# A change to a kernel

A Trainium2 kernel in raw Bass. Each change is traced through the code before it is run; then its result is given, and at the end why.

## The inputs

From the reference program:

~~~python
D_MODEL = 2048
BATCH = 1
SEQ = 256
DEPTH = 1
DEC_BATCH = 8
DEC_SEQ = 1
PAST_LEN = 2048
PAGE_SIZE = 128
HEAD_DIM = 128
HEADS_PER_GROUP = 4
ATT_GROUPS = ((128, 1), (512, 4), (2048, 16))
N_ATT_GROUPS = len(ATT_GROUPS)
N_ATT_HEADS = N_ATT_GROUPS * HEADS_PER_GROUP
ATT_WIDTH = N_ATT_HEADS * HEAD_DIM
ATT_OUT_WIDTH = HEADS_PER_GROUP * HEAD_DIM
ATT_SCALE = HEAD_DIM ** -0.5
ROPE_THETA = 10000.0
QBLOCK = 128
SSM_WIDTH = D_MODEL // 2
SSM_GROUP = 16
SSM_GROUPS = SSM_WIDTH // SSM_GROUP
SSM_STATE = 64
D_FF = ((8 * D_MODEL // 3 + 127) // 128) * 128
IN_WIDTH = 3 * ATT_WIDTH + SSM_WIDTH + 2 * D_MODEL
RMS_EPS = 1e-6
kernel_name = "dilated_attn_s5_gated_macaron_step"
~~~

The reference program's inputs, by name, type and shape:

~~~text
x_prompt: float32 [1, 256, 2048]
x_sample: float32 [8, 1, 2048]
cache_kv_w128: float32 [1, 8, 2, 128, 4, 128]
cache_kv_w512: float32 [1, 8, 2, 512, 4, 128]
cache_kv_w2048: float32 [1, 8, 2, 2048, 4, 128]
state_ssm_re: float32 [1, 8, 64, 64]
state_ssm_im: float32 [1, 8, 64, 64]
ffn1_norm: float32 [1, 2048]
ffn1_w_gate: float32 [1, 2048, 5504]
ffn1_w_up: float32 [1, 2048, 5504]
ffn1_w_down: float32 [1, 5504, 2048]
mix_norm: float32 [1, 2048]
w_in: float32 [1, 2048, 9728]
q_norm: float32 [1, 12, 128]
k_norm: float32 [1, 12, 128]
ssm_lambda_re: float32 [1, 64, 64]
ssm_lambda_im: float32 [1, 64, 64]
ssm_log_dt: float32 [1, 64]
ssm_b_re: float32 [1, 64, 64, 16]
ssm_b_im: float32 [1, 64, 64, 16]
ssm_c_re: float32 [1, 64, 16, 64]
ssm_c_im: float32 [1, 64, 16, 64]
ssm_d: float32 [1, 1024]
glu_w: float32 [1, 1024, 1024]
glu_b: float32 [1, 1024]
w_attn_branch: float32 [1, 512, 2048]
w_ssm_branch: float32 [1, 1024, 2048]
w_out: float32 [1, 2048, 2048]
ffn2_norm: float32 [1, 2048]
ffn2_w_gate: float32 [1, 2048, 5504]
ffn2_w_up: float32 [1, 2048, 5504]
ffn2_w_down: float32 [1, 5504, 2048]
~~~

## The kernel

This version passes the check below. Parts that the changes do not touch are left out, as marked.

~~~python
import numpy as np
import concourse.bass as bass
from concourse import mybir
D = 2048
P = 128
KD = D // P
NT = 256
NS = 8
T = NT + NS
FF = 5504
HD = 128
NSLOT = 4
GROUPS = ((128, 1), (512, 4), (2048, 16))
NG = len(GROUPS)
NH = NG * NSLOT
BACK = 128
SW = 1024
SC = SW // P
NTILE = 32
STEP = 4
NB = NT // STEP
# ... lines 22 to 34 left out
MIX_PHASES = [("u", 4, 4, 1), ("q", 6, 4, 1), ("k", 6, 4, 1), ("v", 6, 4, 1), ("gates_a", 8, 4, 1),
              ("gates_b", 4, 8, 2), ("attn_branch", 2, 4, 4), ("glu", 2, 4, 2), ("ssm_branch", 4, 4, 2),
# ... lines 37 to 42 left out
LAST = ORDER[-1][0]
VEC_LOADS = (("ffn1_norm", 0, 16), ("mix_norm", 16, 16), ("ffn2_norm", 32, 16), ("q_norm", 48, 12),
             ("k_norm", 60, 12), ("glu_b", 72, 8))
V_NORM, V_HEAD, V_GLU, NV = (0, 16, 32), 48, 72, 80
# ... lines 47 to 53 stand in the diff
    past = 2048
    pos = np.concatenate([np.arange(NT), np.full(NS, past)]).astype(np.float32)
    inv = np.power(np.float32(10000.0), -np.arange(HD // 2, dtype=np.float32) * np.float32(2.0 / HD))
# ... lines 57 to 60 left out
    for first, width, base in ((0, P, C_MASK0), (P, NT, C_MASK1)):
        q, k = np.arange(first, first + P)[:, None], np.arange(width)[None, :]
        for g, (_, dil) in enumerate(GROUPS):
# ... lines 64 to 68 left out
        self.name, self.iters, self.slabs, self.groups = name, iters, slabs, groups
# ... lines 70 to 78 left out
    for name, iters, slabs, groups in ORDER:
# ... lines 80 to 86 left out
def below(n, limit):
    return isinstance(n, int) and n < limit
def loop(eng, ph, body, peel=0, tail=0):
    if ph.iters - peel - tail == 1:
        peel = ph.iters - tail
    for i in range(peel):
        body(i)
    if ph.iters - tail > peel:
        with eng.Fori(peel, ph.iters - tail) as i:
            body(i)
    for i in range(ph.iters - tail, ph.iters):
        body(i)
# ... lines 99 to 105 left out
def build_layer(nc, A, O):
    f32, f32r = mybir.dt.float32, mybir.dt.float32r
    ALU, ACT, AX = mybir.AluOpType, mybir.ActivationFunctionType, mybir.AxisListType
    PH, TOTAL = plan()
# ... lines 110 to 112 left out
        at = top[0]
# ... lines 114 to 127 left out
    CH = 4 * KD * T
# ... lines 129 to 133 left out
    ident, mean_w, head_w, ones = (tile(n, [P, P]) for n in ("ident", "mean_w", "head_w", "ones"))
# ... lines 135 to 137 left out
    RX = region(CH)
    x_t = tile("x_t", [P, KD, T], f32, RX)
    u4, att_v, qb1 = tiles(RX, CH, ("u4", [P, NTILE, NS + NB + NS]),
                           ("att_v", [P, NSLOT, T]),
                           ("qb1", [P, NSLOT * HD]))
# ... lines 143 to 153 left out
    RT = region(5 * 8 * T)
# ... lines 155 to 159 left out
    att_hi, att_lo = tiles(RT + 8 * T, 32 * T, ("att_hi", [P, NSLOT, T], f32r), ("att_lo", [P, NSLOT, T], f32r))
# ... lines 161 to 168 left out
    RM = region(QKV)
    qk, v_tok = tiles(RM, QKV, ("qk", [P, 2 * NH, T]),
                      ("v_tok", [P, 2, NH * HD]))
    tab0, tab1, z_out, d_tmp, z_in, xs, p_tmp, sv = tiles(
        RM, QKV, ("tab0", [P, TB]), ("tab1", [P, TB]), ("z_out", [P, 2, 4 * NB]), ("d_tmp", [P, 2, 4 * NB]), ("z_in", [P, 2, 4 * NB]),
        ("xs", [P, 2, 4, NS + 1 + NB]), ("p_tmp", [P, 2, 4 * NB]), ("sv", [P, 2, 4 * NB]))
    tab = [tab0, tab1]
# ... lines 176 to 181 left out
    RV = RR + RRN - 6 * 2048
    vu = [tile(f"vu{k}", [P, NSLOT * HD], f32, RV + 2048 * k) for k in range(6)]
# ... lines 184 to 190 left out
    vec_rows, prm_rows, log_dt, x0_rows = tiles(RM, 4096, ("vec_rows", [P, P]), ("prm_rows", [P, P]), ("log_dt", [P, 2]),
                                                ("x0_rows", [P, 2, 2, P]))
    BASE2 = 4 * (2 * NTILE * NB + NTILE * NB + 2 * NTILE * NB // 2)
    pre, bb_t, ca5, kbig, ca_tmp, im_tmp, c_cur, c_t, b_tmp, d_mask = tiles(
# ... lines 195 to 197 left out
    x0_t = tile("x0_t", [P, 2, NS, NTILE])
    s_new = tile("s_new", [P, 2, NTILE, NS])
# ... lines 200 to 204 left out
    pt_dec = tile("pt_dec", [P, NG, NS * NSLOT])
# ... lines 206 to 209 left out
    pb = nc.alloc_psum_tensor("pb", [P, 4, 512], f32)
    ssm_tab = nc.dram_tensor("ssm_tab", [SC, P, TB], f32).ap()
    q_dram = nc.dram_tensor("q_dram", [NG * NS, NSLOT * HD], f32).ap()
    kv_dram = nc.dram_tensor("kv_dram", [2, NG, NS, NSLOT * HD], f32).ap()
    x_dram = nc.dram_tensor("x_dram", [P, KD * T], f32).ap()
    y_dram = nc.dram_tensor("y_dram", [2, SC, P // 2, 4 * (NS + NB)], f32).ap()
    def sems(names):
        return [nc.alloc_semaphore(n) for n in names.split()]
    slab_loaded = [nc.alloc_semaphore(f"slab_loaded{k}") for k in range(RING)]
    hi_ready, lo_ready, slab_used, evacuated = sems("hi_ready lo_ready slab_used evacuated")
    const_ready, samples_loaded, vec_loaded, vec_t, vec_ready, rows_t, x_ready = sems(
        "const_ready samples_loaded vec_loaded vec_t vec_ready rows_t x_ready")
    half_loaded, w0_hi, w0_lo, xs_t, xs_ready, xs_hi = sems("half_loaded w0_hi w0_lo xs_t xs_ready xs_hi")
    rows_loaded = [nc.alloc_semaphore(f"rows_loaded{k}") for k in range(4)]
    sq_ready, ssq_ready, ssq_zero, xhi_ready, xlo_ready = sems("sq_ready ssq_ready ssq_zero xhi_ready xlo_ready")
    mean_ready, sd_ready, rstd_ready = sems("mean_ready sd_ready rstd_ready")
    gate_ready, silu_ready, hid_ready, acthi_ready, actlo_ready = sems("gate_ready silu_ready hid_ready acthi_ready actlo_ready")
    par_loaded, dt_loaded, dt_rows, prm_t, prm_ready, dt_ready = sems("par_loaded dt_loaded dt_rows prm_t prm_ready dt_ready")
    angles_ready, trig_ready, den_ready, inv_ready, step_done = sems("angles_ready trig_ready den_ready inv_ready step_done")
# ... lines 229 to 235 stand in the diff
    heads_t, rows_ready, rows_stored, v_new_ready, samples_t, samples_ready, qk_new_ready = sems(
        "heads_t rows_ready rows_stored v_new_ready samples_t samples_ready qk_new_ready")
    ku_loaded = [nc.alloc_semaphore(f"ku_loaded{k}") for k in range(4)]
    qb_loaded = [nc.alloc_semaphore(f"qb_loaded{k}") for k in range(3)]
    vu_loaded = [nc.alloc_semaphore(f"vu_loaded{k}") for k in range(2)]
    prod_ready, sc_ready, kq_ready, ds_done, dmax_ready, dexp_ready, dec_step, diag_ready, dt_done, dec_ready = sems(
        "prod_ready sc_ready kq_ready ds_done dmax_ready dexp_ready dec_step diag_ready dt_done dec_ready")
    vs_ready, v_step, v_sum_ready, pv_done, pv_read = sems("vs_ready v_step v_sum_ready pv_done pv_read")
# ... lines 244 to 249 stand in the diff
        "y_stored yt_loaded yl_loaded gelu_ready zhi_ready zlo_ready sgl_ready shi_ready slo_ready")
    xnew_step, st_t, st_rows_ready = sems("xnew_step st_t st_rows_ready")
    att_hi_ready, att_lo_ready, sig_ready, prod_s, m_ready, x_back = sems("att_hi_ready att_lo_ready sig_ready prod_s m_ready x_back")
    yt_ready, yrow_ready, stored = sems("yt_ready yrow_ready stored")
    half_used, last_added, last_moved = sems("half_used last_added last_moved")
    def q_end(name):
        return PH[name].slab0 + PH[name].iters * PH[name].slabs
# ... lines 257 to 263 left out
    K_STORED, QK_STORED, ROWS_STORED = 48, 80, 144
    SAMPLES = NG * NS * NSLOT
    caches = [A["cache_kv_w128"][0], A["cache_kv_w512"][0], A["cache_kv_w2048"][0]]
    new_caches = [O["kv128_s"][0], O["kv512_s"][0], O["kv2048_s"][0]]
    prompt_kv = [O["kv128_p"][0, 0], O["kv512_p"][0, 0], O["kv2048_p"][0, 0]]
# ... lines 269 to 276 stand in the diff
        return ap.rearrange("p n (j i) -> p n i j", i=2)
    def in_order(ap):
        return ap.rearrange("p (i j) -> p j i", i=2)
    H0, H1 = slice(0, NT // 2), slice(NT // 2, T // 2)
    block = nc.Block()
    with block:
        @block.sync
        def _(sync):
            n_stored = [0]
            def put(ph, i, j, src, kt=KS, mt=256):
                slot, turn, n = ph.slab(i, j)
                if not below(n, RING):
                    sync.wait_ge(lo_ready, n - (RING - 1))
                dst = raw[:, slot, 0:kt, :]
                if mt == P:
                    dst = raw[:, slot, :, :].rearrange("p a (b m) -> p (a b) m", b=2)
                src = src.rearrange("(k p) m -> p k m", p=P)
# ... lines 294 to 300 left out
            def shift(g, row, rows, times=1):
                src = caches[g][:, :, bass.ds(row + 1, rows)].rearrange("b t n h d -> (b t) n (h d)")
                dst = new_caches[g][:, :, bass.ds(row, rows)].rearrange("b t n h d -> (b t) n (h d)")
# ... lines 304 to 350 left out
            for name, col0 in (("u", UOFF), ("q", 0), ("k", NH * HD), ("v", 2 * NH * HD), ("gates_a", GOFF)):
                ph = PH[name]
                for i in range(ph.iters):
                    for j in range(4):
# ... lines 355 to 369 left out
                        if 8 <= q_slab < 32:
# ... lines 371 to 377 left out
                            for g in range(2):
                                row, at = 32 * jj + 16 * g, 64 * (jj % 2) + 16 * s
                                sync.dma_start(u4[at:at + 16, 2 * (jj // 2) + g::4, col:col + width],
                                               u_t[row:row + 16, :, part * NB:part * NB + width]).then_inc(u4_loaded, 16)
                        if 0 <= v_slab - UNIT_LOAD < len(UNITS):
# ... lines 383 to 390 left out
                            dil = GROUPS[g][1]
                            src = caches[g][b, 0].rearrange("(m r) h d -> m r (h d)", r=dil)[:, 0, :]
# ... lines 393 to 398 left out
            def store_y(k):
                sync.wait_ge(y_read, k + 1)
                for p in range(2):
                    sync.dma_start(y_dram[p, bass.ds(k, 1)].rearrange("o r (a c) -> (o r) a c", a=4),
                                   u4[64 * p:64 * p + 64, bass.ds(4 * k, 4), 0:NS + NB]).then_inc(y_stored, 16)
            def load_y(half, m):
                jj, g = m // 2, m % 2
                if m == 0:
                    sync.wait_ge(y_stored, 128 * half + 128)
# ... lines 408 to 448 stand in the diff
                    if g == 3:
                        store_y(6 + i)
            loop(sync, PH["attn_branch"], attn_branch, 2)
# ... lines 452 to 457 left out
            loop(sync, PH["glu"], glu, 2)
# ... lines 459 to 474 left out
        def _(act):
            def split_hi(ph, i, j):
                slot, turn, n = ph.slab(i, j)
# ... lines 478 to 525 left out
            def store_table(i, j):
                def row(i, c0, c1):
                    return ssm_tab[bass.ds(i, 1), :, c0:c1].rearrange("o p c -> (o p) c")
                if j == 1 and not below(i, 1):
                    act.wait_ge(kbig_ready, i)
# ... lines 531 to 541 stand in the diff
                for nm in names:
                    ph = PH[nm]
# ... lines 544 to 555 left out
                    half = ph.slabs // 2
# ... lines 557 to 638 left out
            def attention(i, j):
# ... lines 640 to 648 left out
                if i % 2 == 1 and j == 1:
                    act.wait_ge(p_t, h + 1)
                    act.activation(probs_t[:, 0:8], pb[:, 0:2, :].rearrange("p a (b c) -> p (a b) c", b=4), ACT.Copy)
                    act.activation(probs_t[:, 8], pb[:, 2, 0:P], ACT.Copy).then_inc(pt_ready, 1)
                if i % 2 == 1 and j == 3:
                    act.wait_ge(att_done, h + 1)
                    act.activation(att_v[:, h, 0:NT], pb[:, 3, 0:NT], ACT.Copy).then_inc(att_read, 1)
                if i == 7 and j == 0:
                    act.wait_ge(att_read, 3)
                    act.wait_ge(sc_ready, len(UNITS))
                    act.wait_ge(prod_ready, len(UNITS))
                    act.activation(halves(att_hi[:, 0:3])[:, :, :, H0], by_parity(att_v[:, 0:3, 0:NT]), ACT.Copy).then_inc(att_hi_ready, 1)
                if i == 5 and j == 0:
# ... lines 662 to 707 stand in the diff
                act.activation(gates[:, bass.ds(c, 2), :], gates[:, bass.ds(c, 2), :], ACT.Sigmoid).then_inc(sig_ready, 1)
            def vec_load(k, sem):
                name, row, rows = VEC_LOADS[k]
                src = A[name][0]
                if len(src.shape) == 1:
                    src = src.rearrange("(r c) -> r c", c=P)
                act.dma_start(vec_rows[row:row + rows, :], src).then_inc(sem, 16)
            def more_loads(c):
# ... lines 716 to 719 left out
                if c in (3, 4):
                    for t in (2 * c - 6, 2 * c - 5):
                        for g in range(2):
                            src = A["ssm_d"][0].rearrange("(k t g c) -> t g k c", k=SC, t=4, g=2)[t, g]
                            act.dma_start(prm_rows[96 + SC * g:96 + SC * g + SC, 32 * t:32 * t + 32].rearrange("k (a c) -> k a c", a=2),
                                          src[:, None, :].to_broadcast([SC, 2, 16])).then_inc(par_loaded, 16)
                if c in (5, 6):
                    ri, name = c - 5, ("state_ssm_re", "state_ssm_im")[c - 5]
                    act.dma_start(x0_rows[:, ri], A[name][0].rearrange("(k b) (t g) s -> (b t) k (g s)", k=2, g=2)).then_inc(par_loaded, 16)
                if 3 <= c < 8:
# ... lines 730 to 736 stand in the diff
            first_hi(0)
            act.wait_ge(half_loaded, 16)
# ... lines 739 to 832 left out
        def _(dve):
# ... lines 834 to 1037 left out
            def decode(i, j):
# ... lines 1039 to 1050 left out
                if (i, j) == (6, 3):
# ... lines 1052 to 1057 left out
                    dve.tensor_tensor(att_new[:, 0], att_new[:, 0], att_new[:, 2], ALU.add).then_inc(dec_ready, 1)
            def add_values(k):
                dve.wait_ge(pv_done, k + 1)
                dve.tensor_tensor(att_v[:, :, bass.ds(NT + k, 1)], pb[:, 0, PV:PV + NSLOT, None],
                                  att_new[:, 0, bass.ds(NSLOT * k, NSLOT), None], ALU.add).then_inc(pv_read, 1)
            def read_y(k):
                y = u4[:, bass.ds(4 * k, 4), 0:YW].rearrange("p (h g) c -> p h g c", g=2)
                dve.wait_ge(xr_ready, k + 1)
                dve.wait_ge(xi_ready, k + 1)
                dve.tensor_copy(x_fin[:, :, bass.ds(4 * k, 4)], xs[:, :, :, NS + NB])
# ... lines 1068 to 1130 stand in the diff
            dve.memset(mean_w[:], 1.0 / D).then_inc(const_ready, 1)
            dve.wait_ge(vec_t, 1)
# ... lines 1133 to 1249 left out
        def _(pe):
# ... lines 1251 to 1492 left out
            def decode(i, j):
                if (i, j) == (4, 2):
# ... lines 1495 to 1499 left out
                    for g in range(NG):
                        ins = pe.matmul(pb[0:32, 3, NG * P + g:NG * P + g + 1], kq[:, g].rearrange("p b h -> p (b h)"), ones[:, 0:1],
                                        start=True, stop=True)
                    ins.then_inc(ds_done, 1)
                if (i, j) == (6, 2):
                    pe.wait_ge(diag_ready, 1)
                    pe.wait_ge(att_read, 3)
                    for g in range(NG):
                        pe.transpose(pb[:, 3, g * 32:(g + 1) * 32], dec_p[:, g * P:(g + 1) * P], ident[0:32, 0:32])
                    pe.matmul(pb[:, 3, P:P + 96], ones[0:32, :], dec_diag[:].rearrange("p a b -> p (a b)"),
# ... lines 1510 to 1528 stand in the diff
                            t = 2 * a + half
                            at, c0 = slice(64 * g, 64 * g + 64), TB_C + (2 * t + ri) * 64
# ... lines 1531 to 1569 stand in the diff
            pe.wait_ge(const_ready, 2)
            keep_warm(8)
# ... lines 1572 to 1642 left out
        def _(pool):
# ... lines 1644 to 1657 left out
            def parameters():
# ... lines 1659 to 1719 left out
                while n < NB:
                    if 2 * n == NB:
                        pool.wait_ge(slab_used, PH["down00"].slab0 + 2)
                    ur, ui = (scr[:, k, :, None].to_broadcast([P, NTILE, n]) for k in u)
                    cmul(em_tab[:, 0, :, n:2 * n], em_tab[:, 1, :, n:2 * n], em_tab[:, 0, :, 0:n], em_tab[:, 1, :, 0:n], ur, ui,
                         ctmp[:, 0, :, 0:n], ctmp[:, 1, :, 0:n])
# ... lines 1726 to 1732 stand in the diff
                step(pool.memset(kbig[:], 0.0))
                for t in range(4):
                    step(pool.tensor_copy(d_mask[32 * t:32 * t + 32, :], ident[32 * t:32 * t + 32, 32 * t:32 * t + 32]))
                return step
            def half_b(i, step):
# ... lines 1738 to 1741 left out
                for ri, (x, y, op) in enumerate((((0, 0), (1, 1), ALU.subtract), ((0, 1), (1, 0), ALU.add))):
# ... lines 1743 to 1790 left out
            def store_prompt(kv, g):
                pool.wait_ge(rows_ready, 6 * kv + 2 * g + 2)
                src = v_tok[:, :, g * 512:(g + 1) * 512] if kv else k_rows
                dst = prompt_kv[g][kv].rearrange("n h d -> n (h d)")
# ... lines 1795 to 1811 left out
            pool.dma_start(kv_dram[0].rearrange("g b (h d) -> (g b h) d", h=NSLOT), s_rows[0:SAMPLES, HD:2 * HD]).then_inc(rows_stored, 16)
            for n in range(len(UNITS)):
# ... lines 1814 to 1817 left out
            pool.dma_start(kv_dram[1].rearrange("g b (h d) -> (g b h) d", h=NSLOT), s_rows[0:SAMPLES, 2 * HD:3 * HD]).then_inc(rows_stored, 16)
            q_s = qk[:, 0:NH, NT:T].rearrange("p (g h) b -> p g b h", g=NG)
            k_s = qk[:, NH:2 * NH, NT:T].rearrange("p (g h) b -> p g b h", g=NG)
            pool.tensor_tensor(kq[:], q_s, k_s, ALU.mult).then_inc(kq_ready, 1)
# ... lines 1822 to 1837 stand in the diff
                    pool.tensor_tensor(p_tmp[:, 1], sv[:, 1], E[:, 1], ALU.mult).then_inc(zr_step, 1)
                    pool.wait_ge(zr_step, 4 * k + 2)
                    pool.tensor_tensor(z_in[:, 0], p_tmp[:, 0], p_tmp[:, 1], ALU.add).then_inc(zr_ready, 1)
                    pool.wait_ge(scan_ready, 2 * k + 2)
                    pool.tensor_tensor(p_tmp[:, 0], z_out[:, 0], E[:, 0], ALU.mult).then_inc(zr_step, 1)
# ... lines 1843 to 1852 stand in the diff
                for g in range(2):
                    row, at = 32 * jj + 16 * g, 64 * (jj // 2)
                    pool.dma_start(ys_v[row:row + 16], u4[at:at + 16, 2 * (jj % 2) + g::4, 0:NS]).then_inc(yl_loaded, 16)
            pool.wait_ge(pv_done, NS)
# ... lines 1857 to 1859 left out
            for ri, (x, y, op) in enumerate(((0, 1, ALU.subtract), (1, 0, ALU.add))):
                step(pool.tensor_tensor(tmp[0], ar, x0_t[:, x], ALU.mult))
                step(pool.tensor_tensor(tmp[1], ai, x0_t[:, y], ALU.mult))
# ... lines 1863 to 1895 left out
~~~

## The check

Each version is built for the chip and then run in the instruction-level simulator with its race detector on. The run must end, and the outputs must be finite and agree with the reference within bounds. A version can fail by a data race, a semaphore race, a deadlock, NaN or inf, wrong values, a read of memory that it has not written, or a refusal by the build. The simulator fills memory that was never written with NaN and refuses most reads of bytes that still belong to an earlier tile.

## Change 1, to the kernel above

~~~diff
--- before.py
+++ after.py
@@ -47,7 +47,7 @@
 C_COS, C_SIN, C_MASK0 = 0, T, 2 * T
 C_MASK1 = C_MASK0 + NG * P
 NC = C_MASK1 + NG * NT
-TB_B, TB_C, TB_K, TB_E, TB_M, TB = 0, 512, 1024, 1280, 1792, 2048
+TB_B, TB_K, TB_E, TB_M, TB_C, TB = 0, 512, 768, 1280, 1536, 2048
 MAGIC = 1.5 * 2.0 ** 23
 TWO_PI = (6.28125, 0.0019350051879882812, 3.0199157663e-07)
 def shape_constants():
@@ -229,7 +229,7 @@
     tab_stored, e_stored, b_loaded, pre_ready, bb_done, bbt_ready, ca_ready, ca_im_ready, k_done, kbig_ready = sems(
         "tab_stored e_stored b_loaded pre_ready bb_done bbt_ready ca_ready ca_im_ready k_done kbig_ready")
     ca_step, k_step = sems("ca_step k_step")
-    d_zero, lags_open = sems("d_zero lags_open")
+    lags_open, = sems("lags_open")
     u_ready, u4_zero, u4_loaded, spilled, const_loaded = sems("u_ready u4_zero u4_loaded spilled const_loaded")
     head_sq, stat_done, head_sd_ready, head_inv, head_r_ready, t1_ready, rot_ready, cos_ready, qk_ready = sems(
         "head_sq stat_done head_sd_ready head_inv head_r_ready t1_ready rot_ready cos_ready qk_ready")
@@ -244,6 +244,7 @@
     s_done, sm_ready, sm_step, nmax_ready, exp_ready, inv_sum, pn_ready, p_t, pt_ready, att_done, att_read = sems(
         "s_done sm_ready sm_step nmax_ready exp_ready inv_sum pn_ready p_t pt_ready att_done att_read")
     tab_loaded = [nc.alloc_semaphore(f"tab_loaded{k}") for k in range(2)]
+    out_tab_loaded = nc.alloc_semaphore("out_tab_loaded")
     xs_zero, su_done, sv_ready, zr_ready, zi_step, zr_step, scan_ready, xi_ready, xr_ready, y_done, y_read = sems(
         "xs_zero su_done sv_ready zr_ready zi_step zr_step scan_ready xi_ready xr_ready y_done y_read")
     y_stored, yt_loaded, yl_loaded, gelu_ready, zhi_ready, zlo_ready, sgl_ready, shi_ready, slo_ready = sems(
@@ -269,8 +270,8 @@
     UNIT_LOAD, UNIT_USE = 17, 13
     UNITS = [(g, b) for g in range(NG) for b in range(NS)]
     E0, M0 = TB_E, TB_M
-    PV = 4 * (NS + NB)
-    YD, YS, YW = P, P + 2 * (NS + NB), NS + NB
+    YD, YS, YW = 4 * (NS + NB), 0, NS + NB
+    PV = YD + 2 * YW
     def halves(ap):
         return ap.rearrange("p n (i j) -> p n i j", i=2)
     def by_parity(ap):
@@ -408,41 +409,58 @@
                 row, t = 32 * jj + 16 * g, 2 * (jj % 2) + g
                 src = y_dram[jj // 2, 4 * half:4 * half + 4].rearrange("k (s c) (a n) -> c (k s) a n", s=STEP, a=4)[:, :, t, NS:NS + NB]
                 sync.dma_start(yt_v[row:row + 16, 4 * half:4 * half + 4, :].rearrange("c k (s n) -> c (k s) n", s=STEP), src).then_inc(yt_loaded, 16)
+            def table_in(i, h):
+                k = 2 * i + h
+                if below(i, 1):
+                    if h == 0:
+                        sync.wait_ge(att_done, NSLOT)
+                else:
+                    sync.wait_ge(su_done, 2 * k - 2)
+                    sync.wait_ge(xr_ready, k - 1)
+                    sync.wait_ge(xi_ready, k - 1)
+                src = ssm_tab[bass.ds(k, 1), :, 0:TB_C].rearrange("o p c -> (o p) c")
+                sync.dma_start(tab[h][:, 0:TB_C], src).then_inc(tab_loaded[h], 16)
+            def table_out(i, h):
+                k = 2 * i + h
+                if not below(i, 1):
+                    sync.wait_ge(y_done, k - 1)
+                    sync.wait_ge(out_tab_loaded, 16 * k)
+                elif h == 1:
+                    sync.wait_ge(out_tab_loaded, 16)
+                src = ssm_tab[bass.ds(k, 1), :, TB_C:TB].rearrange("o p c -> (o p) c")
+                sync.dma_start(tab[h][:, TB_C:TB], src).then_inc(out_tab_loaded, 16)
+            def values_in(i, h):
+                if below(i, 1):
+                    if h == 0:
+                        sync.wait_ge(prod_ready, len(UNITS))
+                        sync.wait_ge(qk_ready, 2 * NH)
+                        sync.wait_ge(rows_stored, ROWS_STORED)
+                        for kv in range(2):
+                            for g in range(NG):
+                                dst = new_caches[g][:, kv, GROUPS[g][0] - 1].rearrange("b h d -> b (h d)")
+                                sync.dma_start(dst, kv_dram[kv, g]).then_inc(stored, 16)
+                                n_stored[0] += 16
+                else:
+                    sync.wait_ge(pv_done, 2 * i + h - 1)
+                for g, (_, dil) in enumerate(GROUPS):
+                    src = caches[g].rearrange("b t (m r) h d -> b t m r (h d)", r=dil)[bass.ds(2 * i + h, 1), 1, :, 0, :]
+                    sync.dma_start(vu[3 * h + g][:], src.rearrange("o m c -> (o m) c")).then_inc(vu_loaded[h], 16)
             def gates_b(i, ph=PH["gates_b"]):
+                opening = below(i, 1)
                 for j in range(8):
                     put(ph, i, j, cols(w_in, 512 * (j % 4), 512, GOFF + D + i * 512 + 256 * (j // 4)))
-                    if j in (1, 5):
-                        h = j // 4
-                        if below(i, 1):
-                            if h == 0:
-                                sync.wait_ge(prod_ready, len(UNITS))
-                                sync.wait_ge(qk_ready, 2 * NH)
-                                sync.wait_ge(rows_stored, ROWS_STORED)
-                                for kv in range(2):
-                                    for g in range(NG):
-                                        dst = new_caches[g][:, kv, GROUPS[g][0] - 1].rearrange("b h d -> b (h d)")
-                                        sync.dma_start(dst, kv_dram[kv, g]).then_inc(stored, 16)
-                                        n_stored[0] += 16
-                        else:
-                            sync.wait_ge(pv_done, 2 * i + h - 1)
-                        for g, (_, dil) in enumerate(GROUPS):
-                            src = caches[g].rearrange("b t (m r) h d -> b t m r (h d)", r=dil)[bass.ds(2 * i + h, 1), 1, :, 0, :]
-                            sync.dma_start(vu[3 * h + g][:], src.rearrange("o m c -> (o m) c")).then_inc(vu_loaded[h], 16)
+                    if j in ((1, 5) if opening else (0, 4)):
+                        values_in(i, j // 4)
+                    if j in ((3, 7) if opening else (1, 5)):
+                        table_in(i, j // 4)
                     if j in (3, 7):
-                        h = j // 4
-                        if below(i, 1):
-                            if h == 0:
-                                sync.wait_ge(att_done, NSLOT)
-                        else:
-                            sync.wait_ge(y_done, 2 * i + h - 1)
-                        src = ssm_tab[bass.ds(2 * i + h, 1)].rearrange("o p c -> (o p) c")
-                        sync.dma_start(tab[h][:], src).then_inc(tab_loaded[h], 16)
-                        if not below(i, 1):
-                            store_y(2 * i + h - 2)
+                        table_out(i, j // 4)
+                        if not opening:
+                            store_y(2 * i + j // 4 - 2)
                     if isinstance(i, int) and i == ph.iters - 1 and j < 4:
                         load_y(0, 2 * j)
                         load_y(0, 2 * j + 1)
-            loop(sync, PH["gates_b"], gates_b, 1, 1)
+            loop(sync, PH["gates_b"], gates_b, 4)
             def attn_branch(i, ph=PH["attn_branch"]):
                 for g in range(4):
                     put(ph, i, g, cols(A["w_attn_branch"][0], 0, 512, (4 * i + g) * 256))
@@ -531,11 +549,11 @@
                     act.dma_start(row(i - 1, TB_K, TB_E), kbig[:].rearrange("p a g c -> p (a g c)")).then_inc(tab_stored, 16)
                 if j == 5:
                     act.wait_ge(bbt_ready, i + 1)
-                    act.dma_start(row(i, TB_B, TB_C), bb_t[:]).then_inc(tab_stored, 16)
+                    act.dma_start(row(i, TB_B, TB_K), bb_t[:]).then_inc(tab_stored, 16)
                 if j == 7:
                     act.wait_ge(ca_ready, i + 1)
                     act.wait_ge(ca_im_ready, i + 1)
-                    act.dma_start(row(i, TB_C, TB_K).rearrange("p (a c) -> p a c", a=8),
+                    act.dma_start(row(i, TB_C, TB).rearrange("p (a c) -> p a c", a=8),
                                   ca5[:].rearrange("p t a c -> p (t a) c")[:, :, 32:]).then_inc(tab_stored, 16)
             def ffn(f):
                 names = [f"up{f}0", f"down{f}0", f"up{f}1", f"down{f}1", f"up{f}2", f"single{f}", f"down{f}2"]
@@ -662,46 +680,49 @@
                     act.wait_ge(dmax_ready, 1)
                     act.activation(dec_p[:], pb[0:32, 3, 0:NG * P + NG], ACT.Exp, bias=stat[0:32, 9:10], scale=SCALE,
                                    accum_out=stat[0:32, 10:11]).then_inc(dexp_ready, 1)
+            def scale_values(k, h, turn):
+                act.wait_ge(vu_loaded[h], 48 * turn + 48)
+                if below(k, 1):
+                    act.wait_ge(dec_ready, 1)
+                for g in range(NG):
+                    for hh in range(NSLOT):
+                        v = vu[3 * h + g][:, hh * HD:(hh + 1) * HD]
+                        ins = act.activation(v, v, ACT.Copy, scale=pt_dec[:, g, bass.ds(NSLOT * k + hh, 1)])
+                ins.then_inc(vs_ready, 1)
+            def state_in(k):
+                act.wait_ge(su_done, 2 * k + 1)
+                if below(k, 1):
+                    act.wait_ge(xs_zero, 1)
+                else:
+                    act.wait_ge(scan_ready, 2 * k)
+                    act.wait_ge(y_done, k)
+                s_ps = pb[:, 0:2, 0:288].rearrange("p h (a r c) -> p r a h c", a=2, r=2)
+                for ri in range(2):
+                    act.activation(sv[:, ri].rearrange("p (a h c) -> p a h c", a=2, h=2), s_ps[:, ri, :, :, 0:NB], ACT.Copy)
+                    act.activation(s_new[:, ri, bass.ds(4 * k, 4), :].rearrange("p (a h) c -> p a h c", h=2),
+                                   s_ps[:, ri, :, :, NB:NB + NS], ACT.Copy)
+                for ri in range(2):
+                    ins = act.activation(xs[:, ri, :, 0:NS], x0_t[:, ri, :, bass.ds(4 * k, 4)].rearrange("p b t -> p t b"), ACT.Copy)
+                ins.then_inc(sv_ready, 1)
+                act.wait_ge(su_done, 2 * k + 2)
+                act.activation(u4[:, bass.ds(4 * k, 4), 0:YW].rearrange("p (h g) c -> p h g c", g=2),
+                               pb[:, 0:2, YD:YD + 2 * YW].rearrange("p h (g c) -> p h g c", g=2), ACT.Copy).then_inc(sv_ready, 1)
             def gates_b(i, ph=PH["gates_b"]):
+                opening, last = below(i, 1), isinstance(i, int) and i == ph.iters - 1
                 for j in range(8):
                     split_hi(ph, i, j + LEAD)
-                    if j in (0, 3):
-                        h = j // 3
-                        k = 2 * i + h
-                        act.wait_ge(vu_loaded[h], 48 * i + 48)
-                        if below(i, 1) and h == 0:
-                            act.wait_ge(dec_ready, 1)
-                        for g in range(NG):
-                            for hh in range(NSLOT):
-                                v = vu[3 * h + g][:, hh * HD:(hh + 1) * HD]
-                                ins = act.activation(v, v, ACT.Copy, scale=pt_dec[:, g, bass.ds(NSLOT * k + hh, 1)])
-                        ins.then_inc(vs_ready, 1)
-                    if j in (1, 4):
-                        h = j // 4
-                        k = 2 * i + h
-                        act.wait_ge(su_done, 2 * k + 1)
-                        if below(i, 1) and h == 0:
-                            act.wait_ge(xs_zero, 1)
-                        else:
-                            act.wait_ge(scan_ready, 2 * k)
-                            act.wait_ge(y_done, k)
-                        s_ps = pb[:, 0:2, 0:288].rearrange("p h (a r c) -> p r a h c", a=2, r=2)
-                        for ri in range(2):
-                            act.activation(sv[:, ri].rearrange("p (a h c) -> p a h c", a=2, h=2), s_ps[:, ri, :, :, 0:NB], ACT.Copy)
-                            act.activation(s_new[:, ri, bass.ds(4 * k, 4), :].rearrange("p (a h) c -> p a h c", h=2),
-                                           s_ps[:, ri, :, :, NB:NB + NS], ACT.Copy)
-                        for ri in range(2):
-                            ins = act.activation(xs[:, ri, :, 0:NS], x0_t[:, ri, :, bass.ds(4 * k, 4)].rearrange("p b t -> p t b"), ACT.Copy)
-                        ins.then_inc(sv_ready, 1)
-                    if j in (2, 5):
-                        k = 2 * i + j // 4
-                        act.wait_ge(su_done, 2 * k + 2)
-                        act.activation(u4[:, bass.ds(4 * k, 4), 0:YW].rearrange("p (h g) c -> p h g c", g=2),
-                                       pb[:, 2:4, YD:YD + 2 * YW].rearrange("p h (g c) -> p h g c", g=2), ACT.Copy).then_inc(sv_ready, 1)
-                    if below(i, 1) and j == 0:
+                    if j in ((1, 5) if opening else (0, 4)):
+                        state_in(2 * i + j // 4)
+                    if opening and j == 0:
+                        scale_values(0, 0, 0)
+                    if j == 3:
+                        scale_values(2 * i + 1, 1, i)
+                    if j == 7 and not last:
+                        scale_values(2 * i + 2, 0, i + 1)
+                    if opening and j == 0:
                         act.wait_ge(att_read, NSLOT)
                         act.activation(halves(att_hi[:, 3:4])[:, :, :, H0], by_parity(att_v[:, 3:4, 0:NT]), ACT.Copy).then_inc(att_hi_ready, 1)
-                    if isinstance(i, int) and i == ph.iters - 1 and j == 6:
+                    if last and j == 6:
                         act.wait_ge(pv_read, NS)
                         act.activation(halves(att_hi[:])[:, :, :, H1], by_parity(att_v[:, :, NT:T]), ACT.Copy).then_inc(att_hi_ready, 1)
             def sigmoid(c):
@@ -730,7 +751,6 @@
                     vec_load(c - 2, par_loaded)
             vec_load(0, vec_loaded)
             act.wait_ge(const_ready, 2)
-            act.wait_ge(d_zero, 1)
             act.activation(small[:, 2:3], eps_t, ACT.Copy)
             act.wait_ge(vec_ready, 1)
             sample_hi()
@@ -1068,63 +1088,63 @@
                 dve.wait_ge(sv_ready, 2 * k + 2)
                 dve.wait_ge(y_done, k + 1)
                 dve.tensor_tensor(y, y, pb[:, 2:4, YS:YS + 2 * YW].rearrange("p g (h c) -> p h g c", h=2), ALU.add).then_inc(y_read, 1)
+            def state_turn_in(k, h):
+                E, M = tab[h][:, E0:M0].rearrange("p (a c) -> p a c", a=2), tab[h][:, M0:TB_C]
+                dve.wait_ge(sv_ready, 2 * k + 1)
+                if not below(k, 1):
+                    dve.wait_ge(xi_ready, k)
+                dve.tensor_tensor(d_tmp[:, 0], sv[:, 1], E[:, 0], ALU.mult).then_inc(zi_step, 1)
+                dve.tensor_tensor(d_tmp[:, 1], sv[:, 0], E[:, 1], ALU.mult).then_inc(zi_step, 1)
+                dve.wait_ge(zi_step, 5 * k + 2)
+                dve.tensor_tensor(z_in[:, 1], d_tmp[:, 0], d_tmp[:, 1], ALU.subtract).then_inc(zi_step, 1)
+                dve.wait_ge(zi_step, 5 * k + 3)
+                if not below(k, 1):
+                    dve.wait_ge(xr_ready, k)
+                dve.tensor_tensor_scan(z_out[:, 1], M, z_in[:, 1], 0.0, ALU.mult, ALU.add).then_inc(scan_ready, 1)
+                dve.wait_ge(zr_ready, k + 1)
+                dve.tensor_tensor_scan(z_out[:, 0], M, z_in[:, 0], 0.0, ALU.mult, ALU.add).then_inc(scan_ready, 1)
+            def state_turn_back(k, h, last):
+                E = tab[h][:, E0:M0].rearrange("p (a c) -> p a c", a=2)
+                dve.wait_ge(scan_ready, 2 * k + 2)
+                dve.tensor_tensor(d_tmp[:, 0], z_out[:, 0], E[:, 1], ALU.mult).then_inc(zi_step, 1)
+                dve.tensor_tensor(d_tmp[:, 1], z_out[:, 1], E[:, 0], ALU.mult).then_inc(zi_step, 1)
+                if last:
+                    dve.wait_ge(att_hi_ready, 3)
+                    dve.tensor_tensor(halves(att_lo[:])[:, :, :, H1], by_parity(att_v[:, :, NT:T]),
+                                      halves(att_hi[:].bitcast(f32))[:, :, :, H1], ALU.subtract).then_inc(att_lo_ready, 1)
+                dve.wait_ge(zi_step, 5 * k + 5)
+                if below(k, 1):
+                    dve.wait_ge(xs_zero, 1)
+                else:
+                    dve.wait_ge(y_read, k)
+                dve.tensor_tensor(xs[:, 1, :, NS + 1:NS + 1 + NB], d_tmp[:, 0].rearrange("p (t c) -> p t c", t=4),
+                                  d_tmp[:, 1].rearrange("p (t c) -> p t c", t=4), ALU.add).then_inc(xi_ready, 1)
             def gates_b(i, ph=PH["gates_b"]):
+                opening, at_end = below(i, 1), isinstance(i, int) and i == ph.iters - 1
                 for j in range(8):
                     split_lo(ph, i, j + LEAD)
-                    if j == 4:
-                        read_y(2 * i)
-                    if j in (1, 4):
-                        h = j // 4
-                        k = 2 * i + h
-                        E, M = tab[h][:, E0:M0].rearrange("p (a c) -> p a c", a=2), tab[h][:, M0:TB]
-                        dve.wait_ge(sv_ready, 2 * k + 1)
-                        if not (below(i, 1) and h == 0):
-                            dve.wait_ge(xi_ready, k)
-                        dve.tensor_tensor(d_tmp[:, 0], sv[:, 1], E[:, 0], ALU.mult).then_inc(zi_step, 1)
-                        dve.tensor_tensor(d_tmp[:, 1], sv[:, 0], E[:, 1], ALU.mult).then_inc(zi_step, 1)
-                        dve.wait_ge(zi_step, 5 * k + 2)
-                        dve.tensor_tensor(z_in[:, 1], d_tmp[:, 0], d_tmp[:, 1], ALU.subtract).then_inc(zi_step, 1)
-                        dve.wait_ge(zi_step, 5 * k + 3)
-                        if not (below(i, 1) and h == 0):
-                            dve.wait_ge(xr_ready, k)
-                        dve.tensor_tensor_scan(z_out[:, 1], M, z_in[:, 1], 0.0, ALU.mult, ALU.add).then_inc(scan_ready, 1)
-                        dve.wait_ge(zr_ready, k + 1)
-                        dve.tensor_tensor_scan(z_out[:, 0], M, z_in[:, 0], 0.0, ALU.mult, ALU.add).then_inc(scan_ready, 1)
-                    last = isinstance(i, int) and i == ph.iters - 1 and j == 5
+                    if j in ((1, 5) if opening else (0, 4)):
+                        k = 2 * i + j // 4
+                        if not below(k, 1):
+                            read_y(k - 1)
+                        state_turn_in(k, j // 4)
+                    last = at_end and j == 5
                     if last:
                         add_values(NS - 1)
-                    if j in (2, 5):
-                        h = j // 4
-                        k = 2 * i + h
-                        E = tab[h][:, E0:M0].rearrange("p (a c) -> p a c", a=2)
-                        dve.wait_ge(scan_ready, 2 * k + 2)
-                        dve.tensor_tensor(d_tmp[:, 0], z_out[:, 0], E[:, 1], ALU.mult).then_inc(zi_step, 1)
-                        dve.tensor_tensor(d_tmp[:, 1], z_out[:, 1], E[:, 0], ALU.mult).then_inc(zi_step, 1)
-                        if last:
-                            dve.wait_ge(att_hi_ready, 3)
-                            dve.tensor_tensor(halves(att_lo[:])[:, :, :, H1], by_parity(att_v[:, :, NT:T]),
-                                              halves(att_hi[:].bitcast(f32))[:, :, :, H1], ALU.subtract).then_inc(att_lo_ready, 1)
-                        dve.wait_ge(zi_step, 5 * k + 5)
-                        if below(i, 1) and h == 0:
-                            dve.wait_ge(xs_zero, 1)
-                        else:
-                            dve.wait_ge(y_read, k)
-                        dve.tensor_tensor(xs[:, 1, :, NS + 1:NS + 1 + NB], d_tmp[:, 0].rearrange("p (t c) -> p t c", t=4),
-                                          d_tmp[:, 1].rearrange("p (t c) -> p t c", t=4), ALU.add).then_inc(xi_ready, 1)
-                    if j in (2, 5) and not last:
+                    if j in ((2, 6) if opening else (1, 5)):
+                        state_turn_back(2 * i + j // 4, j // 4, last)
+                    if j in ((2, 6) if opening else (2, 5)) and not last:
                         add_values(2 * i + j // 4)
-                    if below(i, 1) and j == 0:
+                    if opening and j == 0:
                         dve.wait_ge(att_hi_ready, 2)
                         dve.tensor_tensor(halves(att_lo[:, 3:4])[:, :, :, H0], by_parity(att_v[:, 3:4, 0:NT]),
                                           halves(att_hi[:, 3:4].bitcast(f32))[:, :, :, H0], ALU.subtract).then_inc(att_lo_ready, 1)
                     if j % 4 == 3:
                         g = j // 4
-                        if below(i, 1) and g == 0:
+                        if opening and g == 0:
                             dve.wait_ge(att_done, NSLOT)
                         times_rstd(gates[:, bass.ds(KD + 4 * i + 2 * g, 2), :], ph, i, g, j).then_inc(evacuated, 1)
-                    if j == 7 and not (isinstance(i, int) and i == ph.iters - 1):
-                        read_y(2 * i + 1)
-            dve.memset(prm_rows[96:P, :], 0.0).then_inc(d_zero, 1)
+            dve.memset(prm_rows[96:P, :], 0.0)
             dve.memset(eps_t, EPS)
             dve.memset(head_w[:], 1.0 / HD)
             dve.memset(ones[:], 1.0)
@@ -1510,19 +1530,20 @@
                               start=True, stop=True).then_inc(dt_done, 1)
             def y_direct(k):
                 h = k % 2
-                if k:
-                    pe.wait_ge(y_read, k)
                 for g in range(2):
                     for half, a in ((0, 0), (1, 1), (0, 1), (1, 0)):
                         at, c0 = slice(64 * half, 64 * half + 64), TB_K + (2 * a + g) * 64
-                        ins = pe.matmul(pb[64 * a:64 * a + 64, 2 + half, YD + g * YW:YD + (g + 1) * YW], tab[h][at, c0:c0 + 64],
+                        ins = pe.matmul(pb[64 * a:64 * a + 64, half, YD + g * YW:YD + (g + 1) * YW], tab[h][at, c0:c0 + 64],
                                         u4[at, bass.ds(4 * k + 2 * a + g, 1), 0:YW], start=True, stop=True)
                 ins.then_inc(su_done, 1)
             def y_products(k):
                 h = k % 2
+                pe.wait_ge(out_tab_loaded, 16 * k + 16)
                 pe.wait_ge(xr_ready, k + 1)
                 pe.wait_ge(xi_ready, k + 1)
                 pe.wait_ge(sv_ready, 2 * k + 2)
+                if k:
+                    pe.wait_ge(y_read, k)
                 for half in range(2):
                     for ri in range(2):
                         for g, a in ((0, 0), (1, 1), (0, 1), (1, 0)):
@@ -1531,39 +1552,41 @@
                             ins = pe.matmul(pb[64 * a:64 * a + 64, 2 + g, YS + half * YW:YS + (half + 1) * YW], tab[h][at, c0:c0 + 64],
                                             xs[at, ri, t, 0:YW], start=ri == 0, stop=ri == 1)
                 ins.then_inc(y_done, 1)
+            def state_products(k):
+                h = k % 2
+                pe.wait_ge(tab_loaded[h], 16 * (k // 2) + 16)
+                if k:
+                    pe.wait_ge(sv_ready, 2 * k)
+                    pe.wait_ge(pv_read, k)
+                else:
+                    pe.wait_ge(u4_loaded, 16 * 48)
+                    pe.wait_ge(att_read, NSLOT)
+                for m in range(4):
+                    for half, g in ((0, 0), (1, 1), (0, 1), (1, 0)):
+                        at, c0 = slice(64 * half, 64 * half + 64), TB_B + m * P + 64 * g
+                        ins = pe.matmul(pb[64 * g:64 * g + 64, half, m * (NS + NB):(m + 1) * (NS + NB)], tab[h][at, c0:c0 + 64],
+                                        u4[at, bass.ds(4 * k + 2 * (m // 2) + g, 1), NS:2 * NS + NB], start=True, stop=True)
+                ins.then_inc(su_done, 1)
+            def value_sums(k):
+                pe.wait_ge(v_sum_ready, k + 1)
+                pe.wait_ge(sv_ready, 2 * k + 2)
+                for hh in range(NSLOT):
+                    ins = pe.matmul(pb[:, 0, PV + hh:PV + hh + 1], vu[3 * (k % 2)][:, hh * HD:(hh + 1) * HD], ones[:, 0:1],
+                                    start=True, stop=True)
+                ins.then_inc(pv_done, 1)
             def gates_b(i, ph=PH["gates_b"]):
                 for j in range(8):
                     if j % 4 == 0:
                         open_group(ph, i, j // 4)
                     slab_products(ph, i, j, j // 4, xg_hi, xg_lo, KS * (j % 4), KS, j % 4 == 0, j % 4 == 3)
-                    if j == 4 or (j == 7 and i < 3):
-                        y_products(2 * i + j // 5)
-                    if j in (1, 4):
-                        h = j // 4
-                        k = 2 * i + h
-                        pe.wait_ge(tab_loaded[h], 16 * i + 16)
-                        if below(i, 1) and h == 0:
-                            pe.wait_ge(u4_loaded, 16 * 48)
-                        else:
-                            pe.wait_ge(pv_read, k)
-                        for m in range(4):
-                            for half, g in ((0, 0), (1, 1), (0, 1), (1, 0)):
-                                at, c0 = slice(64 * half, 64 * half + 64), TB_B + m * P + 64 * g
-                                ins = pe.matmul(pb[64 * g:64 * g + 64, half, m * (NS + NB):(m + 1) * (NS + NB)], tab[h][at, c0:c0 + 64],
-                                                u4[at, bass.ds(4 * k + 2 * (m // 2) + g, 1), NS:2 * NS + NB], start=True, stop=True)
-                        ins.then_inc(su_done, 1)
-                    if j in (2, 5):
-                        h = j // 4
-                        k = 2 * i + h
-                        if below(i, 1) and h == 0:
-                            pe.wait_ge(att_read, NSLOT)
+                    if j in ((2, 6) if i == 0 else (2, 5)):
+                        value_sums(2 * i + j // 4)
+                    if j in ((1, 5) if i == 0 else (0, 4)):
+                        k = 2 * i + j // 4
+                        if k:
+                            y_products(k - 1)
+                        state_products(k)
                         y_direct(k)
-                        pe.wait_ge(v_sum_ready, k + 1)
-                        pe.wait_ge(sv_ready, 2 * k + 1)
-                        for hh in range(NSLOT):
-                            ins = pe.matmul(pb[:, 0, PV + hh:PV + hh + 1], vu[3 * h][:, hh * HD:(hh + 1) * HD], ones[:, 0:1],
-                                            start=True, stop=True)
-                        ins.then_inc(pv_done, 1)
             def keep_warm(n):
                 for _ in range(n):
                     pe.transpose(pa[:, 3, 0:P], ident[:], ident[:])
@@ -1726,7 +1749,7 @@
                     cmul(S(w[0]), S(w[1]), S(u[0]), S(u[1]), S(u[0]), S(u[1]), S(14), S(15))
                     n, u, w = 2 * n, w, u
                 for k in range(SC):
-                    pool.dma_start(ssm_tab[k, :, TB_E:TB].rearrange("p (a t c) -> p a t c", a=3, t=4),
+                    pool.dma_start(ssm_tab[k, :, TB_E:TB_C].rearrange("p (a t c) -> p a t c", a=3, t=4),
                                    em_tab[:, :, 4 * k:4 * k + 4, :]).then_inc(e_stored, 16)
                 pool.wait_ge(e_stored, 16 * SC)
                 step(pool.memset(ca5[:, :, :, 0:16], 0.0))
@@ -1822,16 +1845,17 @@
             pool.wait_ge(att_done, NSLOT)
             pool.wait_ge(rows_stored, ROWS_STORED)
             pool.memset(xs[:, :, :, NS:NS + 1], 0.0).then_inc(xs_zero, 1)
+            def add_groups(k, h):
+                pool.wait_ge(vs_ready, k + 1)
+                pool.tensor_tensor(vu[3 * h][:], vu[3 * h][:], vu[3 * h + 1][:], ALU.add).then_inc(v_step, 1)
+                pool.wait_ge(v_step, k + 1)
+                pool.tensor_tensor(vu[3 * h][:], vu[3 * h][:], vu[3 * h + 2][:], ALU.add).then_inc(v_sum_ready, 1)
             def gates_b(i):
                 for h in range(2):
                     k = 2 * i + h
-                    pool.wait_ge(vs_ready, k + 1)
-                    pool.tensor_tensor(vu[3 * h][:], vu[3 * h][:], vu[3 * h + 1][:], ALU.add).then_inc(v_step, 1)
-                    pool.wait_ge(v_step, k + 1)
-                    pool.tensor_tensor(vu[3 * h][:], vu[3 * h][:], vu[3 * h + 2][:], ALU.add).then_inc(v_sum_ready, 1)
                     E = tab[h][:, E0:M0].rearrange("p (a c) -> p a c", a=2)
                     pool.wait_ge(sv_ready, 2 * k + 1)
-                    if not (below(i, 1) and h == 0):
+                    if not below(k, 1):
                         pool.wait_ge(xr_ready, k)
                     pool.tensor_tensor(p_tmp[:, 0], sv[:, 0], E[:, 0], ALU.mult).then_inc(zr_step, 1)
                     pool.wait_ge(zr_step, 4 * k + 1)
@@ -1843,10 +1867,13 @@
                     pool.wait_ge(zr_step, 4 * k + 3)
                     pool.tensor_tensor(p_tmp[:, 1], z_out[:, 1], E[:, 1], ALU.mult).then_inc(zr_step, 1)
                     pool.wait_ge(zr_step, 4 * k + 4)
-                    if not (below(i, 1) and h == 0):
+                    if not below(k, 1):
                         pool.wait_ge(y_read, k)
                     pool.tensor_tensor(xs[:, 0, :, NS + 1:NS + 1 + NB], p_tmp[:, 0].rearrange("p (t c) -> p t c", t=4),
                                        p_tmp[:, 1].rearrange("p (t c) -> p t c", t=4), ALU.subtract).then_inc(xr_ready, 1)
+                    if not (isinstance(k, int) and k == NS - 1):
+                        add_groups(k + 1, 1 - h)
+            add_groups(0, 0)
             loop(pool, PH["gates_b"], gates_b, 1, 1)
             pool.wait_ge(y_read, SC)
             for jj in range(4):
~~~

### Trace

1. The hunks, in order.
   - Constants: the table becomes B 0, K 512, E 768, M 1280, C 1536, end 2048.
   - Semaphores: `d_zero` is dropped and `out_tab_loaded` is added.
   - PSUM columns: YD=288, YS=0, YW=72, PV=432 in `pb`.
   - Sync: `table_in`, `table_out` and `values_in` are split out, and all four trips are peeled.
   - ACT `store_table`: new column bounds.
   - ACT `gates_b`: `scale_values` moves earlier, and `state_in` joins the state copies with the `u4` copy.
   - ACT start: the `d_zero` wait is removed.
   - DVE: `read_y`, `state_turn_in` and `state_turn_back` move, M ends at `TB_C`, and the `prm_rows` memset loses its increment.
   - PE: `y_direct` moves from banks 2 and 3 to banks 0 and 1 and loses its `y_read` wait. `y_products` gains waits, and `value_sums` waits for `sv_ready` 2k+2.
   - Pool: the E/M store ends at `TB_C`, and `add_groups` runs one k ahead.

2. Table widths. B is 512, K is 768-512=256, E is 512, M is 256 and C is 512. The E/M store covers 1536-768=768=3*4*64. The C store covers 512=8*64. `y_products` reads at most TB_C+7*64+64=2048. Every printed reader uses the names, so the layout agrees.

3. Does removing `d_zero` leave the ssm_d DMA into `prm_rows` racing with the memset? The DVE order is `prm_rows`, `eps_t`, `head_w`, `ones`, then `dve.memset(mean_w[:], 1.0 / D).then_inc(const_ready, 1)`. ACT waits for `const_ready` 2 before going on. The Trainium skill's PSUM page calls the VectorE queue strict FIFO and says engine-attached updates fire on completion. The second producer of `const_ready` is left out. PE also waits for 2, which fits one increment from each of two producers. With that reading, the mean_w increment stands behind the memset and the question closes.

4. Sync reuse of the tables. For k=2, `table_in` waits for `su_done` 2, the end of `y_direct(0)`, which covers the last B and K reads. It also waits for `xr_ready` 1 and `xi_ready` 1, the last E and M reads. For k=7 the values are 12, 6 and 6, which is `y_direct(5)` and the turns of k=5. `table_out(k=2)` waits for `y_done` 1, the end of `y_products(0)`, the last C read of that slot. `out_tab_loaded` is shared, but k=1 waits for 16 and k=2 waits for 32, so one load is in flight at a time. PE waits for 16k+16. No partial count from two DMAs can meet a wait.

5. The first table loads land where `qk` stood. `table_in(0,0)` waits for `att_done` 4, after `values_in(0,0)` waited for `qk_ready` and `rows_stored`. Both precede `table_out(0,0)` on the same issuing sequencer.

6. Is there a cycle? With k=0 at slab 1, PE runs state_products(0) and y_direct(0), giving `su_done` 1 and 2. ACT gives `sv_ready` 1 and 2. DVE and Pool make the scans and `xi_ready`/`xr_ready` 1. value_sums(0) is at slab 2, and add_groups(0) stands before the Pool loop.
   - At k=1, slab 5, PE first runs y_products(0), and DVE's read_y(0) needs only that. ACT state_in(1) needs `scan_ready` 2 and `y_done` 1. State_products(1) needs `pv_read` 1, given by add_values(0) at DVE slab 2.
   - At k=2, trip 1 slab 0, y_products(1) needs `y_read` 1, already given.
   - At k=7, trip 3 slab 4, y_products(6) needs `y_read` 6. value_sums(7) is at slab 5, add_values(7) is there too, and ACT's `pv_read` 8 wait is at slab 6.

   The index of the last `y_products` in this phase stays 6. No cycle appears.

7. Values path. scale_values(1) at ACT slab 3 needs values_in(0,1), issued at sync slab 5. Sync leads by the ring: its put waits only for `lo_ready, n - (RING - 1)`, which is behind slab 3+LEAD. scale_values(2) at trip 0 slab 7 needs values_in(1,0), which waits for `pv_done` 1, given at PE slab 2. Turns 48*turn+48 match three DMAs of 16. This closes.

8. Buffers of the state turns. ACT rewrites `sv` for k after `scan_ready` 2k. That stands behind DVE's own `sv` reads and, through `zr_ready` k, behind Pool's. The sample columns of `xs` are rewritten after `y_done` k. ACT overwrites `u4` columns only after `su_done` 2k+2, so y_direct(k) has read them. Nothing is open here.

9. PSUM columns. State sums fill 0:288 of banks 0 and 1, y_direct fills 288:432 and PV fills 432:436 of bank 0. All stay below 512 and are disjoint. The y_direct and value matmuls each start and stop alone, so clearing written-bits harms no open group. In `y_products`, for each half, ri=0 and then ri=1 go over four different bank and partition-half pairs, so no group is cut.

10. Banks by engine. Value sums write bank 0 after `sv_ready` 2k+2, behind both ACT reads. DVE reads PV after `pv_done`, and state_products(k+1) waits for `pv_read` k+1. `y_products` writes banks 2 and 3 after `y_read` k. These close.

11. That leaves `y_direct(k)`. PE runs:
   - `state_products(k)`, whose last matmul does `ins.then_inc(su_done, 1)`, giving 2k+1;
   - `y_direct(k)` directly behind it, writing `pb[64 * a:64 * a + 64, half, YD + g * YW:...]`, with half 0 and 1 meaning banks 0 and 1 on all 128 partitions. Its former `y_read` wait is gone and no other wait stands before it.

   ACT's `state_in(k)` does `act.wait_ge(su_done, 2 * k + 1)` and then reads `s_ps = pb[:, 0:2, 0:288]` in four activations, over the same two banks and all quadrants. Does anything order those reads against the eight y_direct matmuls?

12. Take k=0. At `su_done`=1, ACT may start once `xs_zero` is 1. PE needs nothing more to issue y_direct(0), whose end is `su_done`=2. ACT waits for 2 only after its four `s_ps` reads. PE waits for `sv_ready` 2 only later, in `value_sums`. Neither direction has an edge. For k=1, ACT also waits for `scan_ready` 2 and `y_done` 1. Both can be met before state_products(1) ends, so the hole repeats.

13. Are disjoint columns enough? The Trainium skill's PSUM page says that a TensorE write and a ScalarE read in one bank and quadrant collide even on disjoint columns, that the hardware does not arbitrate, and that PSUM must be guarded by bank and quadrant. Before the change y_direct wrote banks 2 and 3 while ACT read banks 0 and 1. The old value sums, also in bank 0 on columns disjoint from the state sums, waited for `sv_ready` 2k+1. The move to banks 0 and 1 removed that separation.

14. Weighing. Table reuse, counts, columns and the wait chain hold. The one fault is that y_direct(k) writes banks 0 and 1 while ACT may read them, from k=0 onward. It is unordered on every schedule, since no semaphore path exists. The byte ranges are disjoint, so finite values could still look right, and the race detector is the likely reporter. The forecast is a PSUM bank conflict, first met in the opening trip of `gates_b`.

Verdict before the run: it fails with a data race (chance of passing: 17 in 100).

### Result

The version failed with a data race.

~~~text
PsumBankConflict: PSUM bank conflict (core 0): Activation READ(pb) and the earlier PE WRITE(pb) both use PSUM bank 4, partitions 0-31, and nothing orders them: the earlier instruction is PE instruction #9691 and engine Activation is only synchronized with PE instructions through #9686.
Prior Instruction I-13793 :  PE Matmult out=[dt.float32@pb_set+360:[[2048, 64], [1, 72]]] in=[dt.float32@u4_61_set+80:[[2560, 64], [1, 72]], dt.float32@tab0_97_set+576:[[2048, 64], [1, 64]]] start_tensor_calc=True stop_tensor_calc=True tile_size=(64, 64) tile_position=(0, 0) 
Current Instruction I-3740 : ACT Activation wait:S[xs_zero]>=1 out=[dt.float32@sv_104_set:[[512, 128], [1, 256]]] in=[dt.float32@pb_set:[[2048, 128], [144, 2], [512, 2], [1, 64]], 0, 1, 0] func=ActivationFunctionType.Copy 
~~~

## Trying a fix

Steps 11 to 13 found this fault. PE #9691 is a `y_direct(0)` matmul into `pb` at column 360, YD+YW, of bank 4. The ACT copy into `sv` reads that bank, synchronized only through #9686, the `su_done` wait. `y_direct` has to wait for `sv_ready` 2k+1.

~~~diff
--- before.py
+++ after.py
@@ -1531,4 +1531,5 @@
             def y_direct(k):
                 h = k % 2
+                pe.wait_ge(sv_ready, 2 * k + 1)
                 for g in range(2):
                     for half, a in ((0, 0), (1, 1), (0, 1), (1, 0)):
~~~

`sv_ready` 2k+1 stands behind all four `s_ps` reads, so the direct sums start only when ACT has left banks 0 and 1. ACT needs `su_done` 2k+1, `scan_ready` 2k and `y_done` k for it, all given by work before `y_direct(k)`, so no cycle arises. ACT's second increment needs `su_done` 2k+2, behind this wait. The remaining risk is a later fault hidden so far, such as a wait in left-out lines. Chance of passing: 84 in 100.

The patched version passed the check.

The run confirms that the added wait closes the conflict and meets no cycle or wrong value; the patched version was not run on a chip. For k=0 ACT also needs `xs_zero` 1, which the try did not list: Pool gives it after its waits for `att_done` and `rows_stored`, and the pass shows no deadlock through it. It cures the fault: `y_direct(k)` can no longer write beside ACT's four `s_ps` reads. Given up is their overlap, and also the overlap with the two `xs` copies, the last of which carries the increment. The new PSUM columns and the table split stay. The dropped `d_zero` and the other hunks passed only together.

## Why change 1 failed

The deciding rule is in the message and on the Trainium skill's PSUM page: accesses of two engines to one bank and quadrant must be ordered, disjoint columns included. By that page an overlap on a chip raises `PSUM_COLLISION` and mostly gives the reader wrong data, so a chip is at risk too (not run). Before the change `y_direct` wrote `pb[..., 2 + half, ...]`, other banks than those of the `s_ps` reads.

The trace in hindsight. The trace's forecast was right, and steps 11 to 13 decided it.

Step 3 guessed the second producer of `const_ready`, which is left out. Step 7 rested on `RING` and `LEAD`, whose values are not printed, for sync's lead over ACT. The patched version keeps both arrangements and passes, which settles them for the simulator only, along with the table reuse, cycle and column checks of steps 4 to 10. No second fault showed.

To carry over. When a change moves a matmul's output into a PSUM bank and quadrant that another engine reads or writes, check that every matmul into that bank and quadrant is ordered against those accesses, not only the matmuls that produce the columns accessed: either the other engine waits for the last of them, or the later ones wait for the other engine.
